# A change to a kernel

A Trainium2 kernel in raw Bass. Each change is traced through the code before it is run; then its result is given, and at the end why.

## The inputs

From the reference program:

~~~python
D_MODEL = 1024
BATCH = 1
SEQ = 1024
DEPTH = 2
GRID_W = 64
Q_BLOCK = 128
HEAD_DIM = 64
EPS = 1e-6
ROPE_THETA = 10000.0
A_HEADS = 8
A_KV_HEADS = 2
A_GROUPS = A_HEADS // A_KV_HEADS
A_Q = A_HEADS * HEAD_DIM
A_KV = A_KV_HEADS * HEAD_DIM
A_OUT = A_Q
B_HEADS = 8
B_NOPE = 64
B_ROPE = 32
B_V = 64
B_Q_LORA = 256
B_KV_LORA = 128
B_OUT = B_HEADS * B_V
C_HEADS = 16
C_KV_HEADS = 4
C_GROUPS = C_HEADS // C_KV_HEADS
C_Q = C_HEADS * HEAD_DIM
C_KV = C_KV_HEADS * HEAD_DIM
WINDOW = 128
EVEN_IN = A_Q + 2 * A_KV + A_OUT + B_Q_LORA + B_KV_LORA + B_ROPE + B_OUT
EVEN_MIX = A_OUT + B_OUT
ODD_IN = C_Q + 2 * C_KV + C_Q
ODD_MIX = C_Q
N_EVEN = (DEPTH + 1) // 2
N_ODD = DEPTH // 2
DEPTH_2 = 1
CHUNK = 64
D_MIX = D_MODEL
D_LRU = D_MIX // 2
LRU_BLOCKS = 8
LRU_BLOCK = D_LRU // LRU_BLOCKS
CONV_WIDTH = 4
LRU_C = 8.0
GLA_HEADS = 4
GLA_DV = (D_MIX - D_LRU) // GLA_HEADS
GLA_DK = GLA_DV // 2
GLA_K = GLA_HEADS * GLA_DK
GLA_V = GLA_HEADS * GLA_DV
GATE_RANK = 16
GATE_TAU = 16.0
def setup_inputs(seed=0):
    out = dict(first_inputs(seed))
    for name, value in second_inputs(seed + 1).items():
        if name != "x":
            out[name + "_2"] = value
    return out
def setup_inputs(seed=0):
    import zlib
    import numpy as np
    out = dict(_drawn_inputs(seed))
    spreads = {}
    factors = {'norm_w': 8.0,
     'a_q_norm': 8.0,
     'a_k_norm': 8.0,
     'b_q_lora_norm': 8.0,
     'b_kv_lora_norm': 8.0,
     'c_sink': 8.0,
     'norm1_2': 2.899,
     'lru_ba_2': 36.326,
     'lru_bi_2': 32.542,
     'gla_b_alpha_2': 8.0,
     'gla_norm_2': 6.818,
     'norm2_2': 4.29,
     'final_norm_2': 7.767,
     'conv_b_2': 3.217}
    for name, (base, spread) in spreads.items():
        noise = np.random.default_rng([zlib.crc32(name.encode()), seed]).standard_normal(out[name].shape)
        drawn = base * np.exp(spread * noise) if base else spread * noise
        out[name] = __import__('jax').numpy.asarray(drawn.astype(out[name].dtype))
    for name, factor in factors.items():
        out[name] = (out[name] * factor).astype(out[name].dtype)
    return out
~~~

## The kernel

This version passes the check below. Parts that the changes do not touch are left out, as marked.

~~~python
from contextlib import ExitStack
import numpy as np
import concourse.bass as bass
from concourse import mybir
F32 = mybir.dt.float32
F32R = mybir.dt.float32r
ALU = mybir.AluOpType
ACT = mybir.ActivationFunctionType
AX_X = mybir.AxisListType.X
P = 128
SEQ = 1024
DM = 1024
TT = SEQ // P
DT = DM // P
# ... lines 15 to 17 left out
GRID_W = 64
# ... lines 19 to 30 left out
E_Q, E_K, E_V, E_GA, E_CQ, E_CKV, E_KR, E_GB = 0, 512, 640, 768, 1280, 1536, 1664, 1696
O_Q, O_K, O_V, O_G = 0, 1024, 1280, 1536
S_LX, S_LG, S_Q, S_K, S_V, S_G, S_Z = 0, 512, 1024, 1280, 1536, 2048, 2560
def shape_constants():
# ... lines 35 to 51 left out
    row, col = tok // GRID_W, tok % GRID_W
# ... lines 53 to 55 left out
    at = angles(tok, B_ROPE)
# ... lines 57 to 65 left out
    at, where = 0, {}
# ... lines 67 to 70 left out
class Signal:
    def __init__(self, sem, known):
        self.sem, self.known, self.n, self.values = sem, known, 0, {}
    def up(self, *key, by=1):
        self.n += by
        self.values[key] = self.n
        return self.sem, by
    def landed(self, *key):
        return self.up(*key, by=16)
    def at(self, *key):
        return self.sem, (1 if self.known is None else self.known[key])
# ... lines 82 to 88 left out
    def up(self, *key):
        return self.chain.up(self.name, *key)
    def at(self, *key):
        return self.chain.at(self.name, *key)
def rows(i, n=P):
    return slice(i * n, (i + 1) * n)
def halves(h):
    return slice(h * HALF, (h + 1) * HALF)
def build(nc, d, where, known):
    pe, act, dve, pool, sp = nc.tensor, nc.scalar, nc.vector, nc.gpsimd, nc.sync
    ctx = ExitStack()
    signals = {}
    def signal(name):
        signals[name] = Signal(ctx.enter_context(nc.semaphore(name)), known[name] if known else None)
        return signals[name]
    BASE = 16512
    def place(name, kb, shape, dt=F32):
        return nc.alloc_sbuf_tensor_at(name, shape, dt, offset=BASE + int(kb * 1024))
# ... lines 107 to 109 left out
    ps = ctx.enter_context(nc.psum_tensor("ps", [P, 8, HALF], F32))
    def pair(b, r=slice(0, P)):
        return ps[r, b:b + 2, :].rearrange("p b n -> p (b n)")
    MOD = place("MOD", 0, [P, 48])
    COLA = place("COLA", 0.25, [P, P])
    COLB = place("COLB", 0.75, [P, 48])
    GS = place("GS", 1.0, [P, 2, DT])
    ONEC = place("ONEC", 1.0625, [P, 1])
    CS = place("CS", 1.09375, [P, DT])
    MS, SR, RC, RC2 = (place(n, 1.125 + 0.03125 * i, [P, TT]) for i, n in enumerate(("MS", "SR", "RC", "RC2")))
    GAINS = place("GAINS", 1.25, [P, DT])
    QKG = place("QKG", 1.28125, [P, 5])
    S1 = place("S1", 1.3125, [P, TT])
    SML = place("SML", 1.34375, [P, 2, 3, TT])
    NM, RS, RI, MX, ES = (place(n, 1.53125 + 0.03125 * i, [P, 4]) for i, n in enumerate(("NM", "RS", "RI", "MX", "ES")))
# ... lines 125 to 127 left out
    IDENT = place("IDENT", 2.0625, [P, P])
# ... lines 129 to 132 left out
    X = place("X", 3, [P, DT, SEQ])
    SQX = place("SQX", 35, [P, 3, SEQ])
    MIX = place("MIX", 79.5, [P, DT, SEQ])
    T1 = place("T1", 111.5, [P, 2, SEQ])
# ... lines 137 to 139 left out
    HH = place("HH", 143.5, [P, DT, SEQ], F32R)
    HL = place("HL", 175.5, [P, DT, SEQ], F32R)
# ... lines 142 to 156 left out
    def sp_weights(t):
        s, w = t % 2, tiles[t]
        if t >= 2:
            sp.wait_ge(*w_low.at(t - 2))
        for value in w.after() if w.after else ():
            sp.wait_ge(*value)
        for dst, src in w.pieces(WR[:, s, 0:w.kt, 0:w.m]):
            sp.dma_start(dst, src).then_inc(*w_loaded[s].landed(t))
    def act_high(t):
# ... lines 166 to 169 left out
        act.activation(WH[:, s, 0:w.kt, 0:w.m], WR[:, s, 0:w.kt, 0:w.m], ACT.Copy).then_inc(*w_high.up(t))
    def pool_low(t):
        s, w = t % 2, tiles[t]
        pool.wait_ge(*w_high.at(t))
        pool.tensor_tensor(WL[:, s, 0:w.kt, 0:w.m], WR[:, s, 0:w.kt, 0:w.m], WH[:, s, 0:w.kt, 0:w.m].bitcast(F32),
                           ALU.subtract).then_inc(*w_low.up(t))
# ... lines 176 to 188 left out
    def act_evict(t, dst, func=ACT.Copy, scale=1.0):
        act.wait_ge(*w_used.at(t))
        act.activation(dst, pair(2 * (t % 2), slice(0, tiles[t].m)), func, scale=scale).then_inc(*ev_act.up(t))
    even_in, odd_in, second_in = d["even_w_in"][0], d["odd_w_in"][0], d["w_in_2"][0]
    EVEN_GATES = [tile(cols(even_in, c0 + i * P)) for i in range(4) for c0 in (E_GA, E_GB)]
# ... lines 194 to 211 left out
    EVEN_OUT = [tile(cols(d["even_w_out"][0], i * P), gone="dve") for i in range(8)]
# ... lines 213 to 223 left out
    def act_tiles(ts, evict, first=False, upto=None):
        if first:
            act_high(ts[0])
        for i, t in enumerate(ts):
# ... lines 228 to 231 left out
    tok_summed, ms_made, sr_made, rc_made = signal("tok_summed"), signal("ms_made"), signal("sr_made"), signal("rc_made")
    spread_made, spread_turned = signal("spread_made"), signal("spread_turned")
    def act_square(n, f, buffer=SQX, gain=1.0, made=sq_made, summed=sq_summed):
        if f >= 2:
            act.wait_ge(*summed.at(n, f - 2))
        act.activation(buffer[:, f % 2, :], X[:, f, :], ACT.Square, scale=gain).then_inc(*made.up(n, f))
    def dve_no_squares(n, buffer=SQX, summed=sq_summed):
        dve.memset(buffer[:, 2, :], 0.0).then_inc(*summed.up(n, -1))
    def dve_add_square(n, f, buffer=SQX, made=sq_made, summed=sq_summed):
        dve.wait_ge(*made.at(n, f))
        dve.wait_ge(*summed.at(n, f - 1))
        dve.tensor_tensor(buffer[:, 2, :], buffer[:, 2, :], buffer[:, f % 2, :], ALU.add).then_inc(*summed.up(n, f))
    def pe_token_sums(n, bank, buffer=SQX, summed=sq_summed):
        pe.wait_ge(*summed.at(n, DT - 1))
        for t in range(TT):
            last = pe.matmul(ps[:, bank, t:t + 1], buffer[:, 2, rows(t)], ONEC[:, 0:1], start=True, stop=True)
        last.then_inc(*tok_summed.up(n))
    def act_root(n):
        act.wait_ge(*ms_made.at(n))
        act.activation(SR[:, :], MS[:, :], ACT.Sqrt).then_inc(*sr_made.up(n))
    def dve_inverse_root(n, sums, out):
        dve.tensor_scalar(MS[:, :], sums, 1.0 / DM, EPS, ALU.mult, ALU.add).then_inc(*ms_made.up(n))
        dve.wait_ge(*sr_made.at(n))
        dve.reciprocal(out[:, :], SR[:, :]).then_inc(*rc_made.up(n))
    def dve_spread(n, rc):
        dve.wait_ge(*rc_made.at(n))
        dve.tensor_copy(SQX[:, 0, :].rearrange("p (t n) -> p t n", t=TT),
                        rc[:, :].unsqueeze(2).to_broadcast([P, TT, P])).then_inc(*spread_made.up(n))
    def pe_spread(n):
        pe.wait_ge(*spread_made.at(n))
        for t in range(TT):
            last = pe.transpose(pair(6)[:, rows(t)], SQX[:, 0, rows(t)], IDENT[:, :])
        last.then_inc(*spread_turned.up(n))
    n_scaled, n_high, n_low = signal("n_scaled"), signal("n_high"), signal("n_low")
    def dve_normalize(n, gain, shift, turned=None):
        dve.wait_ge(*spread_turned.at(turned or n))
        for f in range(DT + 1):
            if f < DT:
                if f >= 2:
                    dve.wait_ge(*n_low.at(n, f - 2))
                dve.scalar_tensor_tensor(T1[:, f % 2, :], X[:, f, :], gain[:, f:f + 1], pair(6), ALU.mult,
                                         ALU.mult).then_inc(*n_scaled.up(n, f))
            if f:
                p = f - 1
                dve.wait_ge(*n_high.at(n, p))
                dve.scalar_tensor_tensor(HL[:, p, :], T1[:, p % 2, :], shift[:, p:p + 1] if shift is not None else 0.0,
                                         HH[:, p, :].bitcast(F32), ALU.add, ALU.subtract).then_inc(*n_low.up(n, p))
    def act_normalize(n, shift):
        for f in range(DT):
            act.wait_ge(*n_scaled.at(n, f))
            act.activation(HH[:, f, :], T1[:, f % 2, :], ACT.Identity,
                           bias=shift[:, f:f + 1] if shift is not None else 0.0).then_inc(*n_high.up(n, f))
    m_high, m_low = signal("m_high"), signal("m_low")
    def act_split_mix(n):
        for f in range(DT):
            act.activation(HH[:, f, :], MIX[:, f, :], ACT.Copy).then_inc(*m_high.up(n, f))
    def dve_split_mix(n):
        for f in range(DT):
            dve.wait_ge(*m_high.at(n, f))
            dve.tensor_tensor(HL[:, f, :], MIX[:, f, :], HH[:, f, :].bitcast(F32), ALU.subtract).then_inc(*m_low.up(n, f))
    def dve_residual(t, f, gate=None):
        dve.wait_ge(*w_used.at(t))
        dve.scalar_tensor_tensor(X[:, f, :], pair(2 * (t % 2)), gate[:, f:f + 1] if gate is not None else 1.0, X[:, f, :],
                                 ALU.mult, ALU.add).then_inc(*ev_dve.up(t))
    def act_out_tiles(ts, n, more=None):
        for f, t in enumerate(ts):
            if f + 1 < DT:
                act_high(t + 1)
            act.wait_ge(*ev_dve.at(t))
            act_square(n, f)
# ... lines 302 to 310 stand in the diff
    rows_b = [("q_lora", d["b_q_lora_norm"], 2), ("kv_lora", d["b_kv_lora_norm"], 1),
              ("conv_w", d["conv_w_2"], 16), ("conv_b", d["conv_b_2"], 4), ("lru_ba", d["lru_ba_2"], 4),
              ("lru_bi", d["lru_bi_2"], 4), ("lambda", d["lru_lambda_2"], 4),
              ("b_alpha", d["gla_b_alpha_2"], 2), ("gla_norm", d["gla_norm_2"], 1)]
    col, packs = {}, []
    for pack, columns, of in ((PACKA, COLA, rows_a), (PACKB, COLB, rows_b)):
        r0 = 0
        for name, src, n in of:
            flat = src.rearrange(("a b c -> (a b c)", "a b -> (a b)", "a -> a")[3 - len(src.shape)])
            packs.append((pack[r0:r0 + n, :], flat.rearrange("(r p) -> r p", p=P)))
            col[name] = columns[:, r0:r0 + n]
            r0 += n
    for j, name in enumerate(("a_q_norm", "a_k_norm")):
# ... lines 324 to 330 stand in the diff
    aw_loaded = [signal("aw_loaded0"), signal("aw_loaded1")]
# ... lines 332 to 345 stand in the diff
            if k >= 2:
                dve.wait_ge(*mod_step.at(layer, t, k - 2))
                dve.scalar_tensor_tensor(acc, w, c, acc, ALU.mult, ALU.add).then_inc(*mod_step.up(layer, t, k))
            else:
                dve.tensor_scalar(acc, w, c, None, ALU.mult).then_inc(*mod_step.up(layer, t, k))
        even, odd = AC[layer][:, u, 0, :], AC[layer][:, u, 1, :]
        dve.wait_ge(*mod_step.at(layer, t, DT - 1))
        dve.tensor_tensor(even, even, odd, ALU.add).then_inc(*mod_tiles.up(layer, t))
# ... lines 354 to 360 stand in the diff
        last.then_inc(*mod_sum.up(layer, t))
    def act_mod_columns(layer, t):
# ... lines 363 to 468 stand in the diff
    VFA = place("VFA", 75, [P, SEQ])
    COSA, SINA = place("COSA", 3, [P, SEQ]), place("SINA", 7, [P, SEQ])
    RG0, RT2, RSQ, RWD = (place("RG0", 11, [P, 2, SEQ]), place("RT2", 19, [P, SEQ]), place("RSQ", 23, [P, 2, SEQ]),
                          place("RWD", 31, [P, SEQ]))
    SWAPA, BLK, SWAPB = place("SWAPA", 43, [P, P]), place("BLK", 43.5, [P, P]), place("SWAPB", 79, [P, P])
    COSB, SINB = place("COSB", 111.5, [P, SEQ]), place("SINB", 115.5, [P, SEQ])
# ... lines 475 to 479 left out
    rope_copied, rope_sr = signal("rope_act").steps("copied", "sr")
    rope_ms, rope_rc, rope_spread, rope_parts, rope_added, rope_done = signal("rope_dve").steps(
        "ms", "rc", "spread", "parts", "added", "done")
    va_turned, va_copied, krs_high, krs_low = signal("va_turned"), signal("va_copied"), signal("krs_high"), signal("krs_low")
    lat_summed, lat_turned = signal("lat_pe").steps("summed", "turned")
    lat_copied, lat_sr, lat_high = signal("lat_act").steps("copied", "sr", "high")
# ... lines 486 to 493 stand in the diff
            sp.dma_start(t[:, :], const(n)).then_inc(*tables_in.landed(i))
        for t in EVEN_PROJ[:-1]:
            sp_weights(t + 1)
    def act_rope_copy(t, r, gain, rows_=slice(0, P), square=True, G=None):
        g = (G if G is not None else RG0)[rows_, r % 2, :]
        act.wait_ge(*w_used.at(t))
        if not square:
            act.activation(g, pair(2 * (t % 2), rows_), ACT.Copy, scale=gain).then_inc(*ev_act.up(t))
            return
        act.activation(g, pair(2 * (t % 2), rows_), ACT.Copy, scale=gain).then_inc(*rope_copied.up(r))
        act.activation(RSQ[rows_, r % 2, :], pair(2 * (t % 2), rows_), ACT.Square).then_inc(*ev_act.up(t))
    def pe_rope_swap(t, r, swap, rows_=slice(0, P), G=None):
# ... lines 506 to 514 left out
    def dve_rope_norm(r):
        ms, sr, rc = (SMR[:, j, :] for j in range(3))
        dve.tensor_scalar(ms, ps[:, 4, 0:2 * TT], 1.0 / HD, EPS, ALU.mult, ALU.add).then_inc(*rope_ms.up(r))
# ... lines 518 to 525 left out
    def dve_rope_add(r, dst, cos, sin, rows_=slice(0, P), G=None, T2=None):
# ... lines 527 to 530 left out
        dve.tensor_tensor(dst, t2, g, ALU.add).then_inc(*rope_added.up(r))
    def pe_even_proj():
        pe.wait_ge(*tables_in.at(6))
        for j, t in enumerate(EVEN_PROJ):
            pe_tile(t, HH, HL)
            if 2 <= j < 7:
                r = j - 2
                pe.wait_ge(*rope_spread.at(r))
                for n in range(TT):
                    last = pe.transpose(pair(4)[:, rows(n)], RWD[:, rows(n)], IDENT[:, :])
# ... lines 541 to 548 left out
            if j == 6:
                pe.wait_ge(*rope_parts.at(4, 0))
                pe_rope_swap(EVEN_KR, 5, SWAPB, slice(0, B_ROPE)).then_inc(*rope_mm.up(5))
                pe.wait_ge(*rope_done.at(4))
                pe.wait_ge(*ev_act.at(EVEN_V))
                for n in range(TT):
                    last = pe.transpose(pair(4)[:, rows(n)], VFA[:, rows(n)], IDENT[:, :])
# ... lines 556 to 559 left out
        for n in range(2):
            pe.wait_ge(*lat_spread.at(n))
            pe.wait_ge(*ev_act.at(EVEN_LAT[2]))
            for t in range(TT):
                last = pe.transpose(pair(2 * n)[:, rows(t)], WDL[:, n, rows(t)], IDENT[:, :])
            last.then_inc(*lat_turned.up(n))
    def pe_latent_sums(c):
# ... lines 567 to 570 left out
        for n in range(TT):
            last = pe.matmul(ps[:, 4 + c, n:n + 1], SQ2[:, c, rows(n)], ONEC[:, 0:1], start=True, stop=True)
        last.then_inc(*lat_summed.up(c))
    def act_even_proj():
        act.wait_ge(*qk_gains.at())
        for j, t in enumerate(EVEN_PROJ):
            if t + 1 <= EVEN_LAT[-1]:
                act_high(t + 1)
            if 1 <= j < 6:
# ... lines 580 to 587 stand in the diff
            elif j == 5:
                act_evict(t, VFA[:, :])
            elif j == 6:
                act.wait_ge(*rope_added.at(3))
                act_rope_copy(t, 5, 1.0, slice(0, B_ROPE), square=False)
                act.wait_ge(*rope_added.at(5))
                act.activation(KRS[0:32, :], RWD[0:32, :], ACT.Copy).then_inc(*krs_high.up(0))
                act.activation(KRS[32:64, :], RWD[0:32, :], ACT.Copy).then_inc(*krs_high.up(1))
            else:
                c = j - 7
                act.wait_ge(*w_used.at(t))
                act.activation(LAT[:, c, :], pair(2 * (t % 2)), ACT.Copy).then_inc(*lat_copied.up(c))
                act.activation(SQ2[:, c, :], pair(2 * (t % 2)), ACT.Square).then_inc(*ev_act.up(t))
# ... lines 601 to 603 left out
        for j, hi in enumerate((CQH[:, 0, :], CQH[:, 1, :], CKH[:, 0, :])):
            act.wait_ge(*lat_scaled.at(j))
            act.activation(hi, LAT[:, j, :], ACT.Copy).then_inc(*lat_high.up(j))
# ... lines 607 to 609 left out
    def dve_even_proj():
# ... lines 611 to 626 left out
        dve_rope_add(5, RWD[0:B_ROPE, :], COSB, SINB, slice(0, B_ROPE))
        dve.wait_ge(*va_turned.at())
        dve.tensor_copy(VA[:, :, :].rearrange("p t n -> p (t n)"), pair(4)).then_inc(*va_copied.up())
        for i in range(2):
            dve.wait_ge(*krs_high.at(i))
            dve.tensor_tensor(KRS[64 + 32 * i:96 + 32 * i, :], RWD[0:32, :], KRS[0:32, :].bitcast(F32),
                              ALU.subtract).then_inc(*krs_low.up(i))
        dve.wait_ge(*lat_summed.at(1))
        dve.tensor_copy(S1[:, :], ps[:, 5, 0:TT]).then_inc(*lat_ms.up("second"))
        dve.wait_ge(*lat_ms.at("second"))
        dve.tensor_tensor(S1[:, :], ps[:, 4, 0:TT], S1[:, :], ALU.add).then_inc(*lat_ms.up("both"))
        dve.wait_ge(*lat_ms.at("both"))
        dve.tensor_scalar(SML[:, 0, 0, :], S1[:, :], 1.0 / B_QL, EPS, ALU.mult, ALU.add).then_inc(*lat_ms.up(0))
        dve.wait_ge(*lat_summed.at(2))
        dve.tensor_scalar(SML[:, 1, 0, :], ps[:, 6, 0:TT], 1.0 / B_KVL, EPS, ALU.mult, ALU.add).then_inc(*lat_ms.up(1))
# ... lines 642 to 647 left out
        for j, (hi, lo, gain) in enumerate(((CQH[:, 0, :], CQL[:, 0, :], col["q_lora"][:, 0:1]),
                                            (CQH[:, 1, :], CQL[:, 1, :], col["q_lora"][:, 1:2]),
                                            (CKH[:, 0, :], CKL[:, 0, :], col["kv_lora"][:, 0:1]))):
            dve.wait_ge(*lat_turned.at(j // 2))
            dve.wait_ge(*lat_copied.at(j))
            dve.scalar_tensor_tensor(LAT[:, j, :], LAT[:, j, :], gain, pair(2 * (j // 2)), ALU.mult,
                                     ALU.mult).then_inc(*lat_scaled.up(j))
            dve.wait_ge(*lat_high.at(j))
            dve.tensor_tensor(lo, LAT[:, j, :], hi.bitcast(F32), ALU.subtract).then_inc(*lat_low.up(j))
# ... lines 657 to 711 left out
    def act_query(D, h, piece):
        g, base = D.tag, (h % 2) * HD
        if piece < 2:
            if h >= 2 and piece == 0:
                act.wait_ge(*s_done.at(g, 8 * (h - 2) + 7))
            act.activation(D.QD1[rows(piece, HD), h % 2, :], D.q(h), ACT.Copy).then_inc(*q_high.up(g, h, piece))
        elif piece == 2:
            act.activation(D.KS[base:base + HD, h % 2, :], KN[base:base + HD, h // 2, :], ACT.Copy).then_inc(*k_high.up(g, h))
        else:
            src, at = QR[rows(h % 4, 32), h // 4, :], rope_parts_of(h)[piece - 3]
            act.activation(D.QRS[at:at + 32, h % 2, :], src, ACT.Copy).then_inc(*r_high.up(g, h, piece - 3))
    def rest_query(eng, D, h, piece):
        g, base = D.tag, (h % 2) * HD
        q_low, k_low, r_low = lows(h)
        if piece < 2:
            eng.wait_ge(*q_high.at(g, h, 1))
            eng.tensor_tensor(D.QD2[rows(piece, HD), h % 2, :], D.q(h), D.QD1[base:base + HD, h % 2, :].bitcast(F32),
                              ALU.subtract).then_inc(*q_low.up(g, h, piece))
        elif piece == 2:
            eng.wait_ge(*k_high.at(g, h))
            eng.tensor_tensor(D.KS[HD - base:2 * HD - base, h % 2, :], KN[base:base + HD, h // 2, :],
                              D.KS[base:base + HD, h % 2, :].bitcast(F32), ALU.subtract).then_inc(*k_low.up(g, h))
        else:
# ... lines 735 to 737 left out
            eng.tensor_tensor(D.QRS[at:at + 32, h % 2, :], src, D.QRS[parts[0]:parts[0] + 32, h % 2, :].bitcast(F32),
                              ALU.subtract).then_inc(*r_low.up(g, h, piece - 3))
    def pool_values(D, h):
# ... lines 741 to 747 left out
        pool.tensor_tensor(v[:, :, HD:P], D.values(h), v[:, :, 0:HD].bitcast(F32), ALU.subtract).then_inc(*v_low.up(g, h))
# ... lines 749 to 794 left out
    def dve_dense(D):
# ... lines 796 to 798 left out
        for s in range(N + 6):
# ... lines 800 to 803 left out
            if 2 <= s < N + 2:
# ... lines 805 to 807 left out
                for j in range(2):
                    dve.wait_ge(*h_out.at(g, p, j))
                    at = (slice(0, P), slice(4 * j, 4 * j + 4), rows(p % 2))
                    dve.tensor_tensor(D.PTL[p // 2 % 2][at], ps[:, 4 + j, :].rearrange("p (k n) -> p k n", k=4),
                                      D.PTH[p // 2 % 2][at].bitcast(F32), ALU.subtract).then_inc(*l_out.up(g, p, j))
# ... lines 813 to 819 left out
            if s >= 7 and s % 2 == 1:
# ... lines 821 to 829 left out
                dve.tensor_tensor(D.O2[o, pg % 2, :], ps[0:HD, 6 + pg % 2, 0:2 * P], D.OT[o, pg % 2, :],
                                  ALU.add).then_inc(*o2_done.up(g, pg))
    def act_dense(D):
# ... lines 833 to 835 left out
        for s in range(N + 6):
            c = slice(s % 4, s % 4 + 1)
            if 2 <= s < N + 2:
# ... lines 839 to 841 left out
                for j in range(2):
                    act.wait_ge(*t_done.at(g, p, j))
                    act.activation(D.PTH[p // 2 % 2][:, 4 * j:4 * j + 4, rows(p % 2)],
                                   ps[:, 4 + j, :].rearrange("p (k n) -> p k n", k=4), ACT.Copy).then_inc(*h_out.up(g, p, j))
            if s < N:
# ... lines 847 to 849 left out
                act.activation(D.PR[:, s % 3, :], pair(2 * (s % 2)), ACT.Exp, bias=NM[:, c],
                               accum_out=RS[:, c]).then_inc(*e_done.up(g, s))
            if s >= 6 and s % 2 == 0:
# ... lines 853 to 856 left out
                act.activation(D.OT[rows(pg // 4 % 2, HD), pg % 2, :], ps[HD:P, 6 + pg % 2, 0:2 * P],
                               ACT.Copy).then_inc(*ot_done.up(g, pg))
# ... lines 859 to 863 left out
    def pool_dense(D):
        g = D.tag
        pool_values(D, 0)
        for s in range(N + 6):
# ... lines 868 to 885 left out
            if h < 8:
                for piece in {1: (0,), 2: (1,), 3: (2,), 4: (3,), 5: (4,)}.get(s % 8, ()):
# ... lines 888 to 892 left out
    def act_a_keys():
        for g in range(A_KV):
            act.wait_ge(*lat_low.at(2))
            act.activation(A.KS[rows(g, HD), g, :], QKA[rows(g, HD), 4, :], ACT.Copy).then_inc(*k_high.up("A", g))
    def dve_a_keys():
        for g in range(A_KV):
            dve.wait_ge(*k_high.at("A", g))
            dve.tensor_tensor(A.KS[rows(1 - g, HD), g, :], QKA[rows(g, HD), 4, :], A.KS[rows(g, HD), g, :].bitcast(F32),
                              ALU.subtract).then_inc(*first_lows[1].up("A", g))
# ... lines 902 to 923 left out
    def sp_b_proj():
        for t in B_PROJ[:2]:
            sp_weights(t)
        sp.wait_ge(*s_done.at("A", N - 1))
        sp.dma_start(UV[:, :], d["b_w_uv"][0].rearrange("c h e -> c (h e)")).then_inc(*uv_in.landed())
        for t in B_PROJ[2:]:
            sp_weights(t)
    def pe_b_proj():
        pe.wait_ge(*e_done.at("A", N - 1))
        for i, t in enumerate(B_PROJ):
# ... lines 934 to 944 left out
        for t in range(TT):
            if t >= 4:
                pe.wait_ge(*vb_copied.at(t - 4))
            for n, (c, w) in enumerate(((CKH, UVH), (CKL, UVH), (CKH, UVL))):
                last = pe.matmul(ps[:, t % 4, :], c[:, 0, rows(t)], w[:, :], start=(n == 0), stop=(n == 2))
            last.then_inc(*vb_done.up(t))
    def act_b_proj():
        act_high(B_PROJ[0])
        for i, t in enumerate(B_PROJ):
            if i + 1 < len(B_PROJ):
                act_high(t + 1)
            if i < 4:
                act_evict(t, QN[:, i, :], scale=B_SCALE)
            elif i < 6:
# ... lines 959 to 962 left out
        act.activation(UVH[:, :], UV[:, :], ACT.Copy).then_inc(*uv_high.up())
        for t in range(TT):
            act.wait_ge(*vb_done.at(t))
            act.activation(VB[:, t, :], ps[:, t % 4, :], ACT.Copy).then_inc(*vb_copied.up(t))
# ... lines 967 to 970 left out
    def dve_b_proj():
        for r in range(2):
# ... lines 973 to 979 left out
            dve.tensor_tensor(dst, BT2[:, :], g, ALU.add).then_inc(*rope_added.up(f"B{r}"))
        dve.wait_ge(*uv_high.at())
        dve.tensor_tensor(UVL[:, :], UV[:, :], UVH[:, :].bitcast(F32), ALU.subtract).then_inc(*uv_low.up())
# ... lines 983 to 988 left out
        pe.wait_ge(*vb_copied.at(TT - 1))
        pe_dense(B)
    def pool_attention_b():
        pool.wait_ge(*vb_copied.at(TT - 1))
        pool_dense(B)
    def sp_even_out():
# ... lines 995 to 1013 stand in the diff
        for t in EVEN_OUT:
            pool_low(t)
    def dve_even_out():
        dve.wait_ge(*mixed.at("B", N // 2 - 1))
        dve_no_squares(1)
        dve_split_mix(0)
        dve.wait_ge(*x_back.at(0))
# ... lines 1021 to 1026 stand in the diff
    QC, KC = place("QC", 3, [P, DT, SEQ]), place("KC", 35, [P, 2, SEQ])
    VC, VFC = place("VC", 43, [P, TT, C_KV * HD]), place("VFC", 51, [P, 2, SEQ])
    vc_turned, vc_copied = signal("vc_turned"), signal("vc_copied")
    ODD_PROJ = ODD_GATES + ODD_Q + ODD_KV
    def sp_odd_proj():
        sp_weights(ODD_PROJ[0])
        sp.wait_ge(*ev_dve.at(EVEN_OUT[-1]))
        sp.dma_start(d["spill"], X[:, :, :]).then_inc(*x_spilled.landed(1))
        for t in ODD_PROJ[1:]:
            sp_weights(t)
    def pe_odd_proj():
        for i, t in enumerate(ODD_PROJ):
            pe_tile(t, HH, HL, made=(lambda k: n_low.at(1, k)) if i == 0 else None)
        for f in range(2):
            pe.wait_ge(*ev_act.at(ODD_KV[2 + f]))
            for t in range(TT):
                last = pe.transpose(pair(4 + 2 * f)[:, rows(t)], VFC[:, f, rows(t)], IDENT[:, :])
            last.then_inc(*vc_turned.up(f))
    def act_odd_proj():
        act_high(ODD_PROJ[0])
        act_normalize(1, MOD[:, 24:32])
        def evict(i, t):
            if i < 8:
                act_evict(t, MIX[:, i, :], ACT.Silu)
            elif i < 16:
                if i == 8:
                    act.wait_ge(*x_spilled.at(1))
                act_evict(t, QC[:, i - 8, :], scale=HD ** -0.5)
# ... lines 1055 to 1060 left out
    def dve_odd_proj():
        dve_normalize(1, GS[:, 1, :], MOD[:, 24:32])
# ... lines 1063 to 1075 left out
    C_RS, C_RI, C_NM = (place(n, 117.5 + 0.03125 * i, [P, 2, 4]) for i, n in enumerate(("C_RS", "C_RI", "C_NM")))
# ... lines 1077 to 1083 left out
    c_mixed, c_wide, c_bias, c_v_high, c_values, c_key_low, c_query_low = c_pool.steps(
        "mixed", "wide", "bias", "v_high", "values", "key_low", "query_low")
# ... lines 1086 to 1094 left out
    def sp_attention_c():
        sp.wait_ge(*w_used.at(ODD_PROJ[-1]))
        sp.dma_start(AWAY[:, :], const("away")).then_inc(*c_tables.landed(0))
        sp.dma_start(SLOPE[:, :], const("slopes")).then_inc(*c_tables.landed(1))
        sp.dma_start(SINK[:, :], d["c_sink"][0:1, :].to_broadcast([P, C_HEADS])).then_inc(*c_tables.landed(2))
    def pe_c_scores(u):
# ... lines 1101 to 1103 left out
        w, t, keys = (hi - lo) * P, 2 * i + p, slice(lo * P, hi * P)
# ... lines 1105 to 1108 left out
        for m, (q, ql) in enumerate(((C_QH, False), (C_QL, True), (C_QH, False))):
# ... lines 1110 to 1118 left out
    def pe_c_turn(u):
# ... lines 1120 to 1125 left out
        for j in range(2):
            for k in range(nk):
                last = pe.transpose(ps[:, 2 + 2 * p + j, rows(k)], C_PR[:, 2 * p + j, rows(3 - nk + k)], IDENT[:, :])
        last.then_inc(*c_turned.up(u))
    def pe_c_spread(g):
# ... lines 1131 to 1133 left out
        for t in range(2):
            last = pe.transpose(ps[:, 7, rows(t)], C_RID[:, rows(t)], IDENT[:, :])
# ... lines 1136 to 1178 left out
    def dve_c_low(u):
# ... lines 1180 to 1182 left out
        dve.tensor_tensor(low, turned, high.bitcast(F32), ALU.subtract).then_inc(*c_low.up(u))
# ... lines 1184 to 1205 left out
    def dve_attention_c():
        dve.wait_ge(*c_tables.at(2))
        dve.tensor_scalar(NSINK[:, :], SINK[:, :], -1.0, None, ALU.mult).then_inc(*c_sinks.up())
        for r in range(2):
            dve.wait_ge(*c_key_high.at(0, r))
            dve.tensor_tensor(C_KL[rows(r, HD), 0, :], KC[0:HD, 0, :], C_KH[0:HD, 0, :].bitcast(F32),
                              ALU.subtract).then_inc(*c_key_low0.up(0, r))
        for t in range(2):
            dve.wait_ge(*c_query_high.at(t))
            dve.tensor_tensor(C_QL[:, t, :], QC[:, t, :], C_QH[:, t, :].bitcast(F32), ALU.subtract).then_inc(
# ... lines 1216 to 1229 left out
    def act_c_keys(i):
        base = (i % 2) * HD
        for r in range(2):
            act.activation(C_KH[rows(r, HD), i, :], KC[base:base + HD, i // 2, :], ACT.Copy).then_inc(*c_key_high.up(i, r))
    def act_c_query(t):
        if t >= 4:
            act.wait_ge(*c_scored.at(2 * (8 * (t // 2 - 2) + 7) + t % 2, 1))
        act.activation(C_QH[:, t % 4, :], QC[:, t, :], ACT.Copy).then_inc(*c_query_high.up(t))
    def act_c_sinks(i):
# ... lines 1239 to 1241 left out
        act.activation(C_SB[:, :, WIN:WIN + 1], NSINK[:, 4 * i:4 * i + 4].unsqueeze(2), ACT.Copy).then_inc(*c_sink.up(i))
    def act_c_raise(u, j):
# ... lines 1244 to 1249 left out
        act.activation(C_PR[:, hd, c0:WIN + 1], C_SB[:, hd, c0:WIN + 1], ACT.Exp, bias=C_NM[:, g % 2, hd:hd + 1], scale=-1.0,
                       accum_out=C_RS[:, g % 2, hd:hd + 1]).then_inc(*c_raised.up(u, j))
    def act_c_high(u):
# ... lines 1253 to 1256 left out
        act.activation(high, turned, ACT.Copy).then_inc(*c_high.up(u))
    def act_c_move(g):
        act.wait_ge(*c_summed.at(g))
        act.activation(C_OT[0:HD, :], ps[HD:P, 6, :], ACT.Copy).then_inc(*c_moved.up(g))
# ... lines 1261 to 1282 left out
    def pool_c_values(i):
# ... lines 1284 to 1289 left out
        pool.tensor_tensor(v[:, :, HD:P], VC[:, :, rows(i, HD)], v[:, :, 0:HD].bitcast(F32),
                           ALU.subtract).then_inc(*c_values.up(i))
# ... lines 1292 to 1297 left out
    def pool_c_keys(i):
        base = (i % 2) * HD
        for r in range(2):
            pool.wait_ge(*c_key_high.at(i, 1))
            c_pool_in_turn()
            pool.tensor_tensor(C_KL[rows(r, HD), i, :], KC[base:base + HD, i // 2, :],
                               C_KH[base:base + HD, i, :].bitcast(F32), ALU.subtract).then_inc(*c_key_low.up(i, r))
    def pool_c_query(t):
        pool.wait_ge(*c_query_high.at(t))
        c_pool_in_turn()
        pool.tensor_tensor(C_QL[:, t, :], QC[:, t, :], C_QH[:, t % 4, :].bitcast(F32), ALU.subtract).then_inc(
# ... lines 1309 to 1349 left out
    def sp_odd_out():
        sp_weights(ODD_OUT[0])
        sp.wait_ge(*c_mixed.at(NG - 1))
        sp.dma_start(X[:, :, :], d["spill"]).then_inc(*x_back.landed(1))
# ... lines 1354 to 1377 left out
    def dve_odd_out():
# ... lines 1379 to 1387 left out
        dve.wait_ge(*tok_summed.at("gained"))
        dve_inverse_root(2, ps[:, 4, 0:TT], RC)
        dve.wait_ge(*rc_made.at(2))
        dve.tensor_tensor(RC2[:, :], RC[:, :], RC[:, :], ALU.mult).then_inc(*rc_squared.up(0))
# ... lines 1392 to 1397 left out
        dve.tensor_tensor(RC2[:, :], RC2[:, :], RC[:, :], ALU.mult).then_inc(*rc_squared.up(2))
        dve.wait_ge(*spread_turned.at(2))
        dve.tensor_copy(SCALE, pair(6)).then_inc(*scale_copied.up())
        dve.tensor_tensor(GAINS[:, :], col["final_norm"], col["norm1"], ALU.mult).then_inc(*gains_made.up())
# ... lines 1402 to 1415 left out
    def act_second_proj():
        act_high(S_PROJ[0])
        act_normalize(2, None)
        act.activation(SP8[:, 0, :], col["lambda"], ACT.Abs).then_inc(*soft.up("abs"))
        act.wait_ge(*soft.at("abs"))
        act.activation(SP8[:, 1, :], SP8[:, 0, :], ACT.Exp, scale=-1.0).then_inc(*soft.up("exp"))
# ... lines 1422 to 1436 left out
    def dve_second_proj():
        dve_normalize(2, GAINS, None, turned="gained")
# ... lines 1439 to 1443 left out
        dve.tensor_scalar(SP8[:, 2, :], SP8[:, 1, :], 2.0, None, ALU.add).then_inc(*soft.up("two"))
# ... lines 1445 to 1450 left out
        dve.memset(SP8[:, 6, :], 1.0 / (2 * terms + 1)).then_inc(*soft.up("sum", terms))
        dve.wait_ge(*soft.at("zz"))
        for k in range(terms - 1, -1, -1):
            dve.wait_ge(*soft.at("sum", k + 1))
            dve.tensor_tensor(SP8[:, 6, :], SP8[:, 6, :], SP8[:, 5, :], ALU.mult).then_inc(*soft.up("times", k))
            dve.wait_ge(*soft.at("times", k))
            dve.tensor_scalar(SP8[:, 6, :], SP8[:, 6, :], 1.0 / (2 * k + 1), None, ALU.add).then_inc(*soft.up("sum", k))
        dve.wait_ge(*soft.at("sum", 0))
# ... lines 1459 to 1461 left out
        dve.scalar_tensor_tensor(SP8[:, 7, :], SP8[:, 6, :], 2.0, SP8[:, 7, :], ALU.mult, ALU.add).then_inc(*soft.up("plus"))
# ... lines 1463 to 1747 left out
    def second_mix(states, recurrent, outputs):
        made = []
        def first():
# ... lines 1751 to 2046 left out
~~~

## The check

Each version is built for the chip and then run in the instruction-level simulator with its race detector on. The run must end, and the outputs must be finite and agree with the reference within bounds. A version can fail by a data race, a semaphore race, a deadlock, NaN or inf, wrong values, a read of memory that it has not written, or a refusal by the build. The simulator fills memory that was never written with NaN and refuses most reads of bytes that still belong to an earlier tile. The race detector takes semaphore waits and drains, with what follows from them, as order. Queue order serves between TensorE's matmuls and transposes, except in the row-tile case below; on another engine it does not order a compute instruction's write after an earlier compute instruction's read, whatever the distance. It also counts as data races, when nothing orders them, two engines on one PSUM bank and 32-partition quadrant, reads included; two matmuls from different row tiles of one tiling mode into one bank and quadrant; and two Pool instructions in which different Q7 cores both read or both write the same 16 partitions, the cores being counted from each operand's start partition. A wait on an engine's compute instruction covers its earlier compute instructions. Most reads of SBUF or PSUM bytes last written under another tensor's name are refused, padding included.

## Change 1, to the kernel above

~~~diff
--- before.py
+++ after.py
@@ -302,9 +302,11 @@
             if more:
                 more(f)
     XIN = place("XIN", 47, [P, TT, DM])
-    AW = [place("AW0", 79.5, [P, 2, DT, 512]), place("AW1", 3, [P, 2, DT, 512])]
-    AC = [place("AC0", 175.5, [P, 2, 2, 512]), place("AC1", 35, [P, 2, 2, 512])]
-    PACKA, PACKB = place("PACKA", 183.5, [P, P]), place("PACKB", 184, [P, P])
+    AWK, ACK = place("AWK", 79.5, [P, 4, 2 * DM]), place("ACK", 119.5, [P, 2 * DM])
+    XN = place("XN", 175.5, [P, DT, SEQ])
+    AW = [place("AW0", 3, [P, 2, DT, 512]), place("AW1", 47, [P, 2, DT, 512])]
+    AC = [place("AC0", 35, [P, 2, 2, 512]), place("AC1", 111.5, [P, 2, 2, 512])]
+    PACKA, PACKB = place("PACKA", 143.5, [P, P]), place("PACKB", 144, [P, P])
     rows_a = [("c", d["c"], 8), ("norm_w", d["norm_w"], 16), ("ada_b", d["ada_b"], 48),
               ("final_norm", d["final_norm"], 8), ("norm1", d["norm1_2"], 8), ("norm2", d["norm2_2"], 8),
               ("final2", d["final_norm_2"], 8)]
@@ -324,7 +326,11 @@
         for h in range(2):
             packs.append((PACKB[r0 + j:r0 + j + 1, h * HD:(h + 1) * HD], d[name]))
         col[name] = COLB[:, r0 + j:r0 + j + 1]
-    ident_in, packs_in, x_in = signal("ident_in"), signal("packs_in"), signal("x_in")
+    ident_in, packs_in = signal("ident_in"), signal("packs_in")
+    x_in = [signal("x_in0"), signal("x_in1")]
+    awk_loaded = [signal(f"awk_loaded{i}") for i in range(4)]
+    act_scaled = signal("act_scaled")
+    awk_used, ack_summed, sums_made, xn_made = signal("awk_used"), signal("ack_summed"), signal("sums_made"), signal("xn_made")
     packs_clear, packs_turned, cols_copied, cs_made = (signal("packs_clear"), signal("packs_turned"), signal("cols_copied"),
                                                        signal("cs_made"))
     x_turned, x_copied, x_spilled, x_back = signal("x_turned"), signal("x_copied"), signal("x_spilled"), signal("x_back")
@@ -332,14 +338,14 @@
     mod_step, mod_tiles, mod_sum, mod_moved, mod_made = (signal("mod_step"), signal("mod_tiles"), signal("mod_sum"),
                                                          signal("mod_moved"), signal("mod_made"))
     def sp_ada(layer, t):
-        if t >= 2:
+        if t >= 2 and layer:
             sp.wait_ge(*mod_tiles.at(layer, t - 2))
         sp.dma_start(AW[layer][:, t % 2, :, :], d["ada_w"][layer].rearrange("(k p) n -> p k n", p=P)[
             :, :, t * 512:(t + 1) * 512]).then_inc(*aw_loaded[t % 2].landed(layer, t))
     def dve_mod_tile(layer, t):
         u = t % 2
         dve.wait_ge(*aw_loaded[u].at(layer, t))
-        if t >= 2:
+        if t >= 2 and layer:
             dve.wait_ge(*mod_sum.at(layer, t - 2))
         for k in range(DT):
             acc, w, c = AC[layer][:, u, k % 2, :], AW[layer][:, u, k, :], CS[:, k:k + 1]
@@ -354,7 +360,7 @@
     def pe_mod_columns(layer, t):
         u = t % 2
         pe.wait_ge(*mod_tiles.at(layer, t))
-        if t >= 2:
+        if t >= 2 and layer:
             pe.wait_ge(*mod_moved.at(layer, t - 2))
         for m in range(4):
             last = pe.matmul(ps[:, 6 + u, m:m + 1], AC[layer][:, u, 0, rows(m)], ONEC[:, 0:1], start=True, stop=True)
@@ -363,106 +369,160 @@
         act.wait_ge(*mod_sum.at(layer, t))
         act.activation(MOD[:, 24 * layer + 4 * t:24 * layer + 4 * t + 4], ps[:, 6 + t % 2, 0:4],
                        ACT.Copy).then_inc(*mod_moved.up(layer, t))
-    def dve_mod_done(layer):
+    def dve_mod_done(layer, first=0):
         dve.wait_ge(*mod_moved.at(layer, 5))
-        m, b = MOD[:, 24 * layer:24 * layer + 24], col["ada_b"][:, 24 * layer:24 * layer + 24]
-        dve.tensor_tensor(m, m, b, ALU.add).then_inc(*mod_made.up(layer, 0))
-        dve.wait_ge(*mod_made.at(layer, 0))
+        m, b = (x[:, 24 * layer + first:24 * layer + 24] for x in (MOD, col["ada_b"]))
+        dve.tensor_tensor(m, m, b, ALU.add).then_inc(*mod_made.up(layer, "sum", first))
+        dve.wait_ge(*mod_made.at(layer, "sum", first))
+        if first == 0:
+            dve_mod_gain(layer)
+    def dve_mod_gain(layer):
         dve.scalar_tensor_tensor(GS[:, layer, :], MOD[:, 24 * layer + 8:24 * layer + 16], 1.0,
-                                 col["norm_w"][:, 8 * layer:8 * layer + 8], ALU.add, ALU.mult).then_inc(*mod_made.up(layer, 1))
-        dve.wait_ge(*mod_made.at(layer, 1))
+                                 col["norm_w"][:, 8 * layer:8 * layer + 8], ALU.add, ALU.mult).then_inc(
+            *mod_made.up(layer, "gain"))
+        dve.wait_ge(*mod_made.at(layer, "gain"))
     def sp_start():
         sp.dma_start(IDENT[:, :], const("ident")).then_inc(*ident_in.landed())
+        for i in range(2):
+            sp.dma_start(XIN[:, 4 * i:4 * i + 4, :], d["x"][0].rearrange("(t p) n -> p t n", p=P)[:, 4 * i:4 * i + 4, :]).then_inc(
+                *x_in[i].landed())
         sp.wait_ge(*packs_clear.at())
         for i, (dst, src) in enumerate(packs):
             sp.dma_start(dst, src).then_inc(*packs_in.landed(i))
-        sp.dma_start(XIN[:, :, :], d["x"][0].rearrange("(t p) n -> p t n", p=P)).then_inc(*x_in.landed())
-        for t in range(6):
-            sp_ada(0, t)
+        for k in range(DT):
+            if k >= 4:
+                sp.wait_ge(*awk_used.at(k - 4))
+            sp.dma_start(AWK[:, k % 4, :], d["ada_w"][0, rows(k), 0:2 * DM]).then_inc(*awk_loaded[k % 4].landed(k))
     def pe_start():
         pe.wait_ge(*ident_in.at())
         pe.wait_ge(*packs_in.at(len(packs) - 1))
-        pe.transpose(ps[:, 0, 0:P], PACKA[:, :], IDENT[:, :])
-        pe.transpose(ps[:, 0, P:2 * P], PACKB[:, :], IDENT[:, :]).then_inc(*packs_turned.up())
-        pe.wait_ge(*x_in.at())
+        pe.transpose(ps[:, 4, 0:P], PACKA[:, :], IDENT[:, :])
+        pe.transpose(ps[:, 4, P:2 * P], PACKB[:, :], IDENT[:, :]).then_inc(*packs_turned.up())
+        for i in range(2):
+            pe.wait_ge(*x_in[i].at())
         for f in range(DT):
             if f >= 2:
                 pe.wait_ge(*x_copied.at(f - 2))
-            elif f == 0:
-                pe.wait_ge(*cols_copied.at())
             for t in range(TT):
                 last = pe.transpose(pair(2 * (f % 2))[:, rows(t)], XIN[:, t, rows(f)], IDENT[:, :])
             last.then_inc(*x_turned.up(f))
-            if 1 <= f < 7:
-                pe_mod_columns(0, f - 1)
-        pe_token_sums(0, 4)
-        pe.wait_ge(*mod_moved.at(0, 5))
-        pe_spread(0)
+            if f == 3:
+                pe_spread(0)
+        pe.wait_ge(*cols_copied.at())
+        for half in range(2):
+            pe.wait_ge(*awk_used.at(DT - 1, half))
+            for m in range(8 * half, 8 * half + 8):
+                last = pe.matmul(ps[:, 4, m:m + 1], ACK[:, rows(m)], ONEC[:, 0:1], start=True, stop=True)
+            last.then_inc(*ack_summed.up(half))
     def act_start():
-        act.wait_ge(*cols_copied.at())
-        act.activation(CS[:, :], col["c"], ACT.Silu).then_inc(*cs_made.up())
+        for t in range(TT):
+            act.wait_ge(*x_in[t // 4].at())
+            if t >= 2:
+                act.wait_ge(*sums_made.at(t - 2))
+            act.activation(SQX[:, t % 2, :], XIN[:, t, :], ACT.Square, accum_out=S1[:, t:t + 1]).then_inc(*sums_made.up(t))
+            if t == 2:
+                act.wait_ge(*cols_copied.at())
+                act.activation(CS[:, :], col["c"], ACT.Silu).then_inc(*cs_made.up())
+        act_root(0)
         for f in range(DT):
-            act.wait_ge(*x_copied.at(f))
-            act_square(0, f)
-            if 1 <= f < 7:
-                act_mod_columns(0, f - 1)
-        act_root(0)
+            act.wait_ge(*x_turned.at(f))
+            act.activation(X[:, f, :], pair(2 * (f % 2)), ACT.Copy).then_inc(*x_copied.up(f))
     def dve_start():
         dve.memset(ONEC[:, :], 1.0)
         dve.memset(PACKA[:, :], 0.0)
         dve.memset(PACKB[:, :], 0.0).then_inc(*packs_clear.up())
-        dve_no_squares(0)
         dve.wait_ge(*packs_turned.at())
-        dve.tensor_copy(COLA[:, :], ps[:, 0, 0:P])
-        dve.tensor_copy(COLB[:, :], ps[:, 0, P:P + 48]).then_inc(*cols_copied.up())
+        dve.tensor_copy(COLA[:, :], ps[:, 4, 0:P])
+        dve.tensor_copy(COLB[:, :], ps[:, 4, P:P + 48]).then_inc(*cols_copied.up())
         dve.wait_ge(*cs_made.at())
+        for k in range(DT):
+            dve.wait_ge(*awk_loaded[k % 4].at(k))
+            if k:
+                dve.wait_ge(*awk_used.at(k - 1))
+            w, c = AWK[:, k % 4, :], CS[:, k:k + 1]
+            if k == 0:
+                dve.tensor_scalar(ACK[:, :], w, c, None, ALU.mult).then_inc(*awk_used.up(k))
+            elif k < DT - 1:
+                dve.scalar_tensor_tensor(ACK[:, :], w, c, ACK[:, :], ALU.mult, ALU.add).then_inc(*awk_used.up(k))
+            else:
+                for half in range(2):
+                    n = slice(half * DM, (half + 1) * DM)
+                    dve.scalar_tensor_tensor(ACK[:, n], w[:, n], c, ACK[:, n], ALU.mult, ALU.add).then_inc(
+                        *awk_used.up(k, half))
+            if k == 1:
+                dve.wait_ge(*sums_made.at(TT - 1))
+                dve_inverse_root(0, S1[:, :], RC)
+                dve_spread(0, RC)
+                dve.wait_ge(*spread_turned.at(0))
+            for f in {2: (0, 1), 3: (2, 3), 4: (4, 5), 5: (6, 7)}.get(k, ()):
+                dve.wait_ge(*x_copied.at(f))
+                dve.tensor_tensor(XN[:, f, :], X[:, f, :], pair(6), ALU.mult).then_inc(*xn_made.up(f))
+        dve.wait_ge(*ack_summed.at(1))
+        dve.tensor_tensor(MOD[:, 0:16], ps[:, 4, 0:16], col["ada_b"][:, 0:16], ALU.add).then_inc(*mod_made.up(0, "sum", "first"))
+        dve.wait_ge(*mod_made.at(0, "sum", "first"))
+        dve_mod_gain(0)
+    def dve_modulate():
+        for f in range(DT + 1):
+            if f < DT and f % 2:
+                if f >= 2:
+                    dve.wait_ge(*n_low.at(0, f - 2))
+                dve.wait_ge(*xn_made.at(f))
+                dve.tensor_scalar(T1[:, f % 2, :], XN[:, f, :], GS[:, 0, f:f + 1], MOD[:, f:f + 1], ALU.mult,
+                                  ALU.add).then_inc(*n_scaled.up(0, f))
+            if f:
+                p = f - 1
+                dve.wait_ge(*n_high.at(0, p))
+                dve.tensor_tensor(HL[:, p, :], T1[:, p % 2, :], HH[:, p, :].bitcast(F32), ALU.subtract).then_inc(
+                    *n_low.up(0, p))
+    def act_modulate():
+        act.wait_ge(*mod_made.at(0, "gain"))
         for f in range(DT):
-            dve.wait_ge(*x_turned.at(f))
-            dve.tensor_copy(X[:, f, :], pair(2 * (f % 2))).then_inc(*x_copied.up(f))
-            if f:
-                dve_add_square(0, f - 1)
-            if f < 6:
-                dve_mod_tile(0, f)
-        dve_add_square(0, DT - 1)
-        dve_mod_done(0)
-        dve.wait_ge(*tok_summed.at(0))
-        dve_inverse_root(0, ps[:, 4, 0:TT], RC)
-        dve_spread(0, RC)
+            if f % 2 == 0:
+                if f >= 2:
+                    act.wait_ge(*n_low.at(0, f - 2))
+                act.activation(T1[:, 0, :], XN[:, f, :], ACT.Identity, bias=MOD[:, f:f + 1],
+                               scale=GS[:, 0, f:f + 1]).then_inc(*act_scaled.up(f))
+                act.wait_ge(*act_scaled.at(f))
+            else:
+                act.wait_ge(*n_scaled.at(0, f))
+            act.activation(HH[:, f, :], T1[:, f % 2, :], ACT.Copy).then_inc(*n_high.up(0, f))
     def sp_even_gates():
         sp_weights(EVEN_GATES[0])
+        sp_weights(EVEN_GATES[1])
         sp.wait_ge(*x_copied.at(DT - 1))
+        sp.wait_ge(*xn_made.at(DT - 1))
         sp.dma_start(d["spill"], X[:, :, :]).then_inc(*x_spilled.landed(0))
         for i, t in enumerate(EVEN_GATES):
-            sp_weights(t + 1)
+            if i:
+                sp_weights(t + 1)
             if i == 1:
                 sp.wait_ge(*x_spilled.at(0))
-                sp.wait_ge(*n_scaled.at(0, DT - 1))
-            if 1 <= i <= 6:
-                sp_ada(1, i - 1)
+                sp_ada(0, 4)
+                sp_ada(0, 5)
     def pe_even_gates():
         for i, t in enumerate(EVEN_GATES):
             pe_tile(t, HH, HL, made=(lambda k: n_low.at(0, k)) if i == 0 else None)
-            if 1 <= i <= 6:
-                pe_mod_columns(1, i - 1)
+            if i in (5, 6):
+                pe_mod_columns(0, i - 1)
     def act_even_gates():
         act_high(EVEN_GATES[0])
-        act_normalize(0, MOD[:, 0:8])
+        act_modulate()
         def evict(i, t):
             act_evict(t, MIX[:, i // 2 + 4 * (i % 2), :], ACT.Silu)
-            if 1 <= i <= 6:
-                act_mod_columns(1, i - 1)
+            if i in (5, 6):
+                act_mod_columns(0, i - 1)
         act_tiles(EVEN_GATES, evict)
     def pool_even_gates():
         for t in EVEN_GATES:
             pool_low(t)
     qk_gains = signal("qk_gains")
     def dve_even_gates():
-        dve_normalize(0, GS[:, 0, :], MOD[:, 0:8])
+        dve_modulate()
         dve.tensor_scalar(QKG[:, 0:4], col["a_q_norm"].to_broadcast([P, 4]), HD ** -0.5, None, ALU.mult)
         dve.tensor_copy(QKG[:, 4:5], col["a_k_norm"]).then_inc(*qk_gains.up())
-        for i in range(6):
-            dve_mod_tile(1, i)
-        dve_mod_done(1)
+        for i in (4, 5):
+            dve_mod_tile(0, i)
+        dve_mod_done(0, 16)
     QKA = place("QKA", 47, [P, 5, SEQ])
     VA = place("VA", 67, [P, TT, P])
     KRS = place("KRS", 71, [P, SEQ], F32R)
@@ -486,8 +546,8 @@
     lat_ms, lat_rc, lat_spread, lat_scaled, lat_low = signal("lat_dve").steps("ms", "rc", "spread", "scaled", "low")
     EVEN_PROJ = EVEN_QK + [EVEN_V, EVEN_KR] + EVEN_LAT
     def sp_even_proj():
-        sp.wait_ge(*mod_tiles.at(1, 5))
-        sp.wait_ge(*mod_sum.at(1, 5))
+        sp.wait_ge(*mod_tiles.at(0, 5))
+        sp.wait_ge(*mod_sum.at(0, 5))
         sp.wait_ge(*n_low.at(0, DT - 1))
         for i, (t, n) in enumerate(((COSA, "cosA"), (SINA, "sinA"), (SWAPA, "swapA"), (BLK, "blk64"), (COSB, "cosB"),
                                     (SINB, "sinB"), (SWAPB, "swapB"))):
@@ -580,8 +640,8 @@
                 act_rope_root(j - 1)
             if j < 5:
                 if j == 0:
-                    act.wait_ge(*mod_tiles.at(1, 5))
-                    act.wait_ge(*mod_sum.at(1, 5))
+                    act.wait_ge(*mod_tiles.at(0, 5))
+                    act.wait_ge(*mod_sum.at(0, 5))
                 if j >= 2:
                     act.wait_ge(*rope_added.at(j - 2))
                 act_rope_copy(t, j, QKG[:, j:j + 1])
@@ -995,19 +1055,26 @@
         sp.wait_ge(*mixed.at("B", N // 2 - 1))
         sp_weights(EVEN_OUT[0])
         sp.dma_start(X[:, :, :], d["spill"]).then_inc(*x_back.landed(0))
-        for t in EVEN_OUT[1:]:
+        sp_weights(EVEN_OUT[1])
+        sp_ada(1, 0)
+        sp_ada(1, 1)
+        for i, t in enumerate(EVEN_OUT[2:]):
             sp_weights(t)
+            if i < 4:
+                sp_ada(1, i + 2)
     def pe_even_out():
         pe.wait_ge(*e_done.at("B", N - 1))
         for f, t in enumerate(EVEN_OUT):
             pe_tile(t, HH, HL, made=(lambda k: m_low.at(0, k)) if f == 0 else None)
+            if f >= 2:
+                pe_mod_columns(1, f - 2)
         pe_token_sums(1, 4)
         pe_spread(1)
     def act_even_out():
         act.wait_ge(*mixed.at("B", N // 2 - 1))
         act_high(EVEN_OUT[0])
         act_split_mix(0)
-        act_out_tiles(EVEN_OUT, 1)
+        act_out_tiles(EVEN_OUT, 1, lambda f: act_mod_columns(1, f - 2) if f >= 2 else None)
         act_root(1)
     def pool_even_out():
         pool_in_turn()
@@ -1021,6 +1088,9 @@
         for f, t in enumerate(EVEN_OUT):
             dve_residual(t, f, MOD[:, 16:24])
             dve_add_square(1, f)
+            if f < 6:
+                dve_mod_tile(1, f)
+        dve_mod_done(1)
         dve.wait_ge(*tok_summed.at(1))
         dve_inverse_root(1, ps[:, 4, 0:TT], RC)
         dve_spread(1, RC)
~~~

### Trace

1. Hunks in order.
 - Layout: adds AWK (79.5), ACK (119.5) and XN (175.5). Moves AW0 to 3, AW1 to 47, AC0 to 35, AC1 to 111.5 and PACKA/PACKB to 143.5/144.
 - Signals: x_in is split in two; adds four awk_loaded, act_scaled, awk_used, ack_summed, sums_made and xn_made.
 - sp_ada, dve_mod_tile, pe_mod_columns: the t-2 waits now hold only for layer 1.
 - dve_mod_done takes `first`; dve_mod_gain is split out with new keys.
 - Start phase: pack transposes move to bank 4; x squares come from XIN with accum_out into S1; ACK is accumulated by DVE and column-summed by PE into bank 4; XN = X times the spread root.
 - dve_modulate and act_modulate replace the normalize pair for n = 0.
 - Gates: two weight tiles are loaded early; ada tiles 4 and 5 of layer 0 run there.
 - Even proj: waits renamed from layer 1 to layer 0.
 - Even out: layer 1 ada tiles are added, with PE columns and ACT moves.

2. Extents in KiB. X is 3 to 35, SQX 35 to 47, XIN 47 to 79, AWK 79.5 to 111.5 (4 x 8), T1 111.5 to 119.5, ACK 2048 x 4 B = 8, so 119.5 to 127.5. HH is 143.5 to 175.5, HL and XN 175.5 to 207.5. PACKA/PACKB lie in HH. The top is 16512 + 212480 = 228992 B, under 229376.

3. Start-phase liveness. PE needs the packs and ident, then x_in. Transposes f = 0 and 1 go out; f = 2 needs x_copied(0). ACT copies X only after act_root(0), which needs ms_made(0), which DVE gives after k = 1. DVE's k = 0 needs cs_made, given by ACT at t = 2 after cols_copied. cols_copied needs only packs_turned. PE's spread sits after f = 3, whose wait is x_copied(1); the spread wait needs rc_made, already on its way. XN f = 0..7 at k = 2..5 needs x_copied up to 7, which needs only PE and ACT. SP's k = 4 load waits awk_used(0). No cycle.

4. SQX: ACT squares alternate slots 0 and 1. DVE writes slot 0 in dve_spread only after `dve.wait_ge(*sums_made.at(TT - 1))`. S1 is read after that same wait. Closed.

5. Bank 4: pack transposes, the DVE copies, then PE matmuls after cols_copied and awk_used(7, half). DVE reads bank 4 only after ack_summed(1). Pair(6) is read by DVE before xn_made(7); layer 0 columns follow mod_tiles(0, 4), much later on DVE. Closed.

6. XN under HL: does HL[:, p] overwrite XN[:, p] too early? HL p is written after n_high(0, p), which ACT raises after waiting on either its own act_scaled(p) or n_scaled(0, p). Both mean the XN read is complete. T1 slot 0 is rewritten by ACT at f after n_low(f - 2), slot 1 by DVE likewise. HH over PACKA: act_modulate first waits mod_made "gain", past packs_turned. Closed.

7. AW0 over X: SP waits x_spilled(0), and before the spill x_copied(7) and xn_made(7). AC0 over SQX: PE's spread read ended before spread_turned(0), awaited by DVE. Closed. With t = 4 and 5 each slot is used once, so the dropped waits lose nothing.

8. ACK at 119.5: whose bytes are these? The declarations run MIX (79.5), T1 (111.5), three left-out lines, HH (143.5). T1 ends at 119.5, so 24 KiB stay free. The weight buffers are WR, WH and WL, each indexed `[:, s, 0:w.kt, 0:w.m]` with two slots, kt up to 8 and m up to 128: 2 x 8 x 128 x 4 B = 8 KiB each, 24 KiB together. Their addresses are not printed, but the rest of SBUF is occupied in phases that use weights (QKA, VA, KRS and VFA fill 47 to 79, tables and rope buffers 3 to 35, MIX 79.5 to 111.5). So they fill 119.5 to 143.5, and ACK lies on one of them.

9. Case ACK on WR. The last SP wait in sp_start is `sp.wait_ge(*awk_used.at(k - 4))` at k = 7, meaning awk_used(3). Next come `sp_weights(EVEN_GATES[0])` and `sp_weights(EVEN_GATES[1])`. For t = 0 and 1, `if t >= 2` skips the slot wait, and `tile(cols(...))` for the gates passes no `after`. Both DMAs write WR slots 0 and 1, 119.5 to 127.5. DVE is then still doing k = 4 to 7 on ACK, and PE has not read ACK in `pe.matmul(ps[:, 4, m:m + 1], ACK[:, rows(m)], ...)`. The x_copied and xn_made waits come after both weight DMAs, so they do not guard them.

10. Does another order of the three buffers save it? If ACK lay on WH, act_high(0) writes slot 0 right after act_start, whose last wait is x_turned(7). PE raises that before `pe.wait_ge(*cols_copied.at())` and the ACK sums; the mod_made "gain" wait comes only afterwards, in act_modulate. If ACK lay on WL, pool_low(0) waits only w_high(0), from the same act_high(0). Lines 166 to 169 are left out, but for t = 0 nothing printed names awk_used or ack_summed. In each case the write to the first 4 KiB is unordered with the half 0 reads.

11. Is there a barrier between start and gates? The assembly of phases is left out. The gates functions carry their own cross-phase waits (x_copied, xn_made, mod_made), which suggests engines run straight on.

12. Even out: AW1 and AC1 (T1's bytes) follow mixed("B", last) on SP and later x_back on DVE. Slot reuse keeps its mod_tiles, mod_sum and mod_moved waits, since layer is 1. PE columns f - 2 = 0..5 use banks 6 and 7; pe_spread(1) comes after rc_made(1), behind dve_mod_done(1). Sound as far as the lines show.

13. Weighing: the ACK overlap is met in the start phase, before any output. The Trainium skill's DMA page says that the ordering available is the completion semaphore; here SP waits on none from the ACK readers. The race detector should report weight-buffer writes against DVE or PE accesses to ACK. Values would probably be damaged too, but the race is met first. The remaining doubt is the unprinted buffer addresses.

Verdict before the run: it fails with a data race (chance of passing: 9 in 100).

### Result

The version failed with a data race.

~~~text
RaceCondition: Single-core race (core 0)
WRITE(WR_80) without proper synchronization with prior op WRITE(ACK_87) which is DVE instruction #17, but this WRITE is only synchronized with DVE instructions through #14. The current op is SDMA packets on HWDGE queue of SP (qSPDynamicHW) engines 0,1,2,3,4,5,6,7,8,9,10,11,12,13,14,15 (#31 on engine 0).
Prior Instruction I-17052 : DVE TensorScalarPtr wait:S[awk_used]>=4 out=[dt.float32@ACK_87_set:[[2048, 128], [1, 2048]]] in=[dt.float32@AWK_86_set:[[8192, 128], [1, 2048]], dt.float32@CS_54_set+4:[[8, 128], [1, 1]], dt.float32@ACK_87_set:[[2048, 128], [1, 2048]]] op0=AluOpType.mult reverse0=False op1=AluOpType.add reverse1=False apply_transpose=False is_tensor_scalar_addr=False is_scalar_tensor_tensor=True is_tensor_tensor_scan=False negate_second_output=False  update:S[awk_used]++1
Current Instruction I-241 :  SP DMACopy out=[dt.float32@WR_80_set:[[2048, 128], [128, 8], [1, 128]]] in=[dt.float32@in_even_w_in_set+768:[[2208, 128], [282624, 8], [1, 128]]] queue=qSPDynamicHW mode=Copy oob_is_err=True cce_op=AluOpType.bypass single_packet=False ant_dge_precooked=True  update:S[w_loaded0]+=16
~~~

## Trying a fix

Step 9 found this fault: SP DMA I-241 writes WR_80 slot 0 while DVE #17, I-17052, accumulates ACK_87 (awk_used at least 4); SP is synchronized with DVE through #14. ACK needs 8 KiB unused until ack_summed(1). T1's 111.5 to 119.5 supplies it and keeps the early weight loads.

~~~diff
--- before.py
+++ after.py
@@ -303,5 +303,5 @@
                 more(f)
     XIN = place("XIN", 47, [P, TT, DM])
-    AWK, ACK = place("AWK", 79.5, [P, 4, 2 * DM]), place("ACK", 119.5, [P, 2 * DM])
+    AWK, ACK = place("AWK", 79.5, [P, 4, 2 * DM]), place("ACK", 111.5, [P, 2 * DM])
     XN = place("XN", 175.5, [P, DT, SEQ])
     AW = [place("AW0", 3, [P, 2, DT, 512]), place("AW1", 47, [P, 2, DT, 512])]
~~~

ACK then ends where the weight buffers begin. T1 is first written by ACT after mod_made "gain" and by DVE after ack_summed(1), so both follow PE's last ACK read, and T1 is rewritten before it is read. AC1 shares the bytes only in even out. The new address adds little risk. A hidden second fault could sit in the handover of AWK to MIX or in the layer 1 tiles, though the printed waits cover both. Chance of passing: 85 in 100.

The patched version passed the check.

The run confirms that ACK at 111.5 clears the race and that no other fault appears; the patched version was not run on a chip. It cures the fault with no wait added and gives up no part of the change. The end of ACK where the weight buffers begin rests on left-out placements. By the printed lines HH above PACKB is free until `act_modulate` writes it, so it should serve as well.

## Why change 1 failed

The deciding rule, from the check, is that two writes to the same bytes with no order between them are a race. Before the change no printed start-phase tensor lay at 119.5 KiB, so the first weight loads, which skip the slot wait at `if t >= 2:`, had nothing there to overwrite. A chip would be exposed too: the DMA and DVE write the same bytes, and the Trainium skill's DMA page says that DMA engines do not wait on semaphores, so any wait has to stand on SP before it issues the load. The damage there was not measured.

The trace in hindsight. The forecast was right. Step 9 decided it: the last awk_used wait covers k = 3, and the weight DMAs follow unguarded while k = 4 to 7 remain; the message names exactly that k = 4 write. Step 8 placed WR, WH and WL in the free 24 KiB by inference. The result settles that WR overlaps ACK, and its pattern confirms the 2048-element row, 8 KiB; the patched version passes with ACK below 119.5, which fits step 8 without proving the order of the three. Step 11 guessed that no barrier separates start from gates, and the reported ordering through #14 supports this for SP. Step 10's cases, ACK on WH or WL, remain untested and leaned on left-out lines. Step 13 says that SP waits on no semaphore from the ACK readers, which is too broad: DVE reads ACK as well as writing it, and SP waits for its awk_used(3). What is missing is a wait that covers k = 4 to 7 and PE's sums. The completion semaphore of the weight DMA, which step 13 cites, could not hold that DMA back either. The value damage in step 13 was not measured.

To carry over. When a scratch buffer is placed over weight staging space, check whether the first prefetches into it, which skip their slot-reuse wait, are ordered after the scratch buffer's last write and last read rather than after an early step of its loop.
